# A change to a kernel

A Trainium2 kernel in Tile for eight cores. Each change is traced through the code before it is run; then its result is given, and at the end why.

## The inputs

From the reference program:

~~~python
D_MODEL = 1024
BATCH = 1
SEQ = 512
DEPTH = 1
N_HEADS = 8
HEAD_DIM = 64
ATTN_WIDTH = N_HEADS * HEAD_DIM
MOBA_BLOCK = 256
MOBA_TOPK = 3
Q_CHUNK = 128
SSM_GROUP = 16
SSM_GROUPS = 32
SSM_WIDTH = SSM_GROUP * SSM_GROUPS
SSM_STATE = 64
DT_MIN = 1e-3
DT_MAX = 1e-1
D_FF = 2816
EPS = 1e-6
IN_WIDTH = 3 * ATTN_WIDTH + SSM_WIDTH + 2 * D_MODEL
SPLIT_POINTS = (ATTN_WIDTH, 2 * ATTN_WIDTH, 3 * ATTN_WIDTH, 3 * ATTN_WIDTH + SSM_WIDTH,
                3 * ATTN_WIDTH + SSM_WIDTH + D_MODEL)
kernel_name = "hybrid_moba_s5_macaron"
_drawn_inputs = setup_float32
def setup_float32(seed: int = 0) -> dict:
    key = jax.random.key(0)
    ks = jax.random.split(key, 32)
    L = DEPTH
    f32 = jnp.float32
    def w(k, shape, fan_in):
        return jax.random.normal(k, shape, f32) * fan_in ** -0.5
    def gain(k, shape):
        return 1.0 + 0.02 * jax.random.normal(k, shape, f32)
    n = jnp.arange(SSM_STATE, dtype=f32)
    lam_re = -0.5 + 0.01 * jax.random.normal(ks[10], (L, SSM_GROUPS, SSM_STATE), f32)
    lam_im = math.pi * n + 0.01 * jax.random.normal(ks[11], (L, SSM_GROUPS, SSM_STATE), f32)
    log_dt = jax.random.uniform(ks[12], (L, SSM_GROUPS), f32, math.log(DT_MIN), math.log(DT_MAX))
    return {
        "x": jax.random.normal(ks[0], (BATCH, SEQ, D_MODEL), f32),
        "ffn1_norm": gain(ks[1], (L, D_MODEL)),
        "ffn1_w_gate": w(ks[2], (L, D_MODEL, D_FF), D_MODEL),
        "ffn1_w_up": w(ks[3], (L, D_MODEL, D_FF), D_MODEL),
        "ffn1_w_down": w(ks[4], (L, D_FF, D_MODEL), D_FF),
        "mix_norm": gain(ks[5], (L, D_MODEL)),
        "w_in": w(ks[6], (L, D_MODEL, IN_WIDTH), D_MODEL),
        "w_attn_up": w(ks[7], (L, ATTN_WIDTH, D_MODEL), ATTN_WIDTH),
        "ssm_lambda_re": lam_re,
        "ssm_lambda_im": lam_im,
        "ssm_log_dt": log_dt,
        "ssm_b_re": w(ks[13], (L, SSM_GROUPS, SSM_STATE, SSM_GROUP), 2 * SSM_GROUP),
        "ssm_b_im": w(ks[14], (L, SSM_GROUPS, SSM_STATE, SSM_GROUP), 2 * SSM_GROUP),
        "ssm_c_re": w(ks[15], (L, SSM_GROUPS, SSM_GROUP, SSM_STATE), 2 * SSM_STATE),
        "ssm_c_im": w(ks[16], (L, SSM_GROUPS, SSM_GROUP, SSM_STATE), 2 * SSM_STATE),
        "ssm_d": jax.random.normal(ks[17], (L, SSM_WIDTH), f32),
        "w_ssm_glu": w(ks[18], (L, SSM_WIDTH, 2 * D_MODEL), SSM_WIDTH),
        "w_out": w(ks[19], (L, D_MODEL, D_MODEL), D_MODEL),
        "ffn2_norm": gain(ks[20], (L, D_MODEL)),
        "ffn2_w_gate": w(ks[21], (L, D_MODEL, D_FF), D_MODEL),
        "ffn2_w_up": w(ks[22], (L, D_MODEL, D_FF), D_MODEL),
        "ffn2_w_down": w(ks[23], (L, D_FF, D_MODEL), D_FF),
        "final_norm": gain(ks[24], (D_MODEL,)),
    }
def setup_float32(seed=0):
    import zlib
    import numpy as np
    out = dict(_drawn_inputs(seed))
    spreads = {}
    factors = {'ffn1_norm': 6.06,
     'mix_norm': 8.0,
     'ssm_lambda_re': 64.0,
     'ssm_lambda_im': 42.76,
     'ssm_log_dt': 44.16,
     'ssm_b_re': 61.216,
     'ssm_b_im': 62.296,
     'ssm_c_re': 60.176,
     'ssm_c_im': 61.352,
     'ffn2_norm': 7.618,
     'final_norm': 8.142}
    for name, (base, spread) in spreads.items():
        noise = np.random.default_rng([zlib.crc32(name.encode()), seed]).standard_normal(out[name].shape)
        drawn = base * np.exp(spread * noise) if base else spread * noise
        out[name] = __import__('jax').numpy.asarray(drawn.astype(out[name].dtype))
    for name, factor in factors.items():
        out[name] = (out[name] * factor).astype(out[name].dtype)
    return out
def setup_inputs():
    return {k: jnp.asarray(v).astype(jnp.bfloat16) for k, v in setup_float32(0).items()}
~~~

## The kernel

This version passes the check below. Parts that the changes do not touch are left out, as marked.

~~~python
import math
import numpy as np
import ml_dtypes
import concourse.bass as bass
from concourse import mybir
from concourse.libnrt import CoreAddress, get_dma_mask_from_physical, logical_to_physical_core_id
ACT = mybir.ActivationFunctionType
ALU = mybir.AluOpType
AX = mybir.AxisListType
BF = mybir.dt.bfloat16
F32 = mybir.dt.float32
FH = mybir.dt.float16
# ... lines 13 to 19 left out
def input_shard_spec():
    return {
# ... lines 22 to 24 left out
        "ffn2_w_gate": (None, None, ALL8),
        "ffn2_w_up": (None, None, ALL8),
        "ffn2_w_down": (None, ALL8, None),
# ... lines 28 to 36 left out
def kernel(tc, ins, outs):
# ... lines 38 to 40 left out
    ident_np = np.eye(128, dtype=np.float32)
# ... lines 42 to 52 left out
    for h in range(8):
        sl = 2.0 ** -(h + 1)
        kb[h, 0] = sl * 256 * (s // 256)
        kb[h, 1] = sl * (s % 256)
        kb[h, 2:] = 1.0
# ... lines 58 to 68 stand in the diff
            nc.vector.tensor_scalar(b[:], v.bitcast(I32), 1, None, op0=ALU.logical_shift_right)
            nc.vector.tensor_scalar(o.bitcast(I32), b[:], -1.0, 1597463007.0, op0=ALU.mult, op1=ALU.add)
            a = wk.tile(shape, F32, name=name + "a")
            for _ in range(2):
                nc.vector.tensor_tensor(a[:], o, o, op=ALU.mult)
                nc.vector.scalar_tensor_tensor(a[:], a[:], -0.5, v, op0=ALU.mult, op1=ALU.mult)
                nc.vector.scalar_tensor_tensor(o, a[:], 1.5, o, op0=ALU.add, op1=ALU.mult)
        gn1_row = sp.tile([8, 128], BF, name="gn1_row")
        nc.scalar.dma_start(out=gn1_row[:], in_=ins["ffn1_norm"][0, :].rearrange("(k p) -> k p", p=128))
        ident_t = sp.tile([128, 128], BF, name="ident_t")
# ... lines 79 to 83 left out
        ident = ident_t[:]
        xr = sp.tile([128, 4, 1024], BF, name="xr", tag="t0")
        for hf in range(4):
            nc.sync.dma_start(
                out=xr[:, :, hf * 256:(hf + 1) * 256],
                in_=ins["x"][0, :, hf * 256:(hf + 1) * 256].rearrange("(t p) d -> p t d", p=128),
            )
        wg1 = wp.tile([128, 8, 352], BF, name="wg1", tag="wgt")
        wu1 = wp.tile([128, 8, 352], BF, name="wu1", tag="wut")
        g1v = ins["ffn1_w_gate"][0].rearrange("(k p) f -> p k f", p=128)
        u1v = ins["ffn1_w_up"][0].rearrange("(k p) f -> p k f", p=128)
# ... lines 95 to 99 left out
        cbf = sp.tile([128, 384], BF, name="cbf")
        nc.sync.dma_start(out=cbf[:], in_=cbf_d[:, :])
        xo = sp.tile([64, 1024], BF, name="xo")
        nc.sync.dma_start(out=xo[:], in_=ins["x"][0, bass.ds(pid * 64, 64), :])
        wd1 = wp.tile([128, 3, 1024], BF, name="wd1")
        nc.sync.dma_start(out=wd1[:, 0:2, :], in_=ins["ffn1_w_down"][0, 0:256, :].rearrange("(k p) d -> p k d", p=128))
        nc.sync.dma_start(out=wd1[0:96, 2, :], in_=ins["ffn1_w_down"][0, 256:352, :])
        lam = sp.tile([128, 2, 3], BF, name="lam")
        ldv = ins["ssm_log_dt"][0].rearrange("(a b) -> b a", b=2)
        for b in range(2):
            nc.gpsimd.dma_start(out=lam[b * 64:(b + 1) * 64, :, 2:3], in_=ldv[b, :].partition_broadcast(64).unsqueeze(2))
# ... lines 111 to 113 left out
        jd = cbf[:, 256:384]
# ... lines 115 to 123 left out
        def act_table(func):
            nc.scalar.activation(out=warm[:], in_=warm[:], func=func)
# ... lines 126 to 136 left out
        dld = sp.tile([128, 4], BF, name="dld")
# ... lines 138 to 149 left out
        ka = sp.tile([66, 512], FH, name="ka")
        nc.sync.dma_start(out=ka[64:66, :], in_=kb_d[bass.ds(pid, 1), 0:2, :].rearrange("o r s -> (o r) s"))
        nc.sync.dma_start(out=qa[64:66, :], in_=kb_d[0, 2:4, :])
        wau = wp.tile([128, 4, 1024], BF, name="wau")
        wgl = wp.tile([128, 4, 2048], BF, name="wgl")
        v4 = ins["w_attn_up"][0].rearrange("(r b p) f -> r b p f", b=4, p=16)
        for b in range(4):
            nc.sync.dma_start(out=wau[:, b, :], in_=v4[:, b])
        g4 = ins["w_ssm_glu"][0].rearrange("(r b p) f -> r b p f", b=4, p=16)
        for b in range(2):
            nc.sync.dma_start(out=wgl[:, b, :], in_=g4[:, b])
        wo = wp.tile([128, 8, 1024], BF, name="wo")
        wg2 = wp.tile([128, 8, 352], BF, name="wg2", tag="wgt")
        wu2 = wp.tile([128, 8, 352], BF, name="wu2", tag="wut")
        wd2 = wp.tile([128, 3, 1024], BF, name="wd2")
        identh = sp.tile([128, 128], FH, name="identh")
        nc.vector.tensor_copy(identh[:], ident)
        idxs = sp.tile([128, 128], BF, name="idxs")
        nc.vector.tensor_scalar(idxs[:], ident, XS, None, op0=ALU.mult)
        onesm = sp.tile([128, 128], BF, name="onesm")
# ... lines 170 to 182 left out
        pb = sp.tile([128, 2, 2, 240], FH, name="pb")
        nc.gpsimd.memset(pb[:], 0.0)
        gn = sp.tile([128, 24], F32, name="gn")
        g1x = sp.tile([128, 8], F32, name="g1x")
        ssx = sp.tile([128, 8], F32, name="ssx")
        rsx = sp.tile([128, 4], F32, name="rsx")
# ... lines 189 to 195 stand in the diff
        psg = psum([128, 8], BF)
        nc.tensor.transpose(psg[:], gn1_row[:], ident[0:8, 0:8])
        nc.vector.tensor_scalar(g1x[:], psg[:], XS, None, op0=ALU.mult)
        for k in range(1, 8):
            xtrans(k)
        for k in range(8):
            if k % 3 < 2:
                nc.vector.tensor_scalar(hT[:, k, :], pst[k][:], g1x[:, k:k + 1], None, op0=ALU.mult)
            else:
                nc.scalar.activation(out=hT[:, k, :], in_=pst[k][:], func=ACT.Copy, scale=g1x[:, k:k + 1])
        for t in range(4):
            for hf in range(2):
                junk = wk.tile([128, 512], BF, name="junk")
                xv = xr[:, t, hf * 512:(hf + 1) * 512]
                acc = ssx[:, 2 * t + hf:2 * t + hf + 1]
# ... lines 211 to 220 left out
        psgu = [psum([128, 512]) for _ in range(4)]
        for k in range(6):
            for f in range(2):
                for i, w in enumerate((wg1, wu1)):
                    nc.tensor.matmul(
                        psgu[2 * f + i][:], w[:, k, FO[f]:FO[f] + FT[f]], hT[:, k, :], start=(k == 0), stop=(k == 7)
                    )
        msx = sp.tile([128, 4], F32, name="msx")
        nc.vector.tensor_reduce(out=msx[:], in_=ssx[:].rearrange("p (t h) -> p t h", h=2), axis=AX.X, op=ALU.add)
        nc.vector.tensor_scalar(msx[:], msx[:], XS * XS / 1024.0, EPS * XS * XS, op0=ALU.mult, op1=ALU.add)
        rsqrt(rsx[:], msx[:], [128, 4], "rx")
        psrb = psum([128, 512])
        for t in range(4):
            nc.tensor.matmul(
                psrb[:, t * 128:(t + 1) * 128], rsx[:, t:t + 1].to_broadcast([128, 128]), identf, start=True, stop=True
            )
        rs0 = sp.tile([128, 512], F32, name="rs0")
        nc.scalar.copy(out=rs0[:], in_=psrb[:])
# ... lines 239 to 252 left out
        def reduce_angle(ang, shape, name):
            n = wk.tile(shape, F32, name=name + "n")
            nc.vector.tensor_scalar(n[:], ang, 1.0 / (2 * math.pi), MAGIC, op0=ALU.mult, op1=ALU.add)
            nc.vector.tensor_scalar(n[:], n[:], -MAGIC, None, op0=ALU.add)
            nc.vector.scalar_tensor_tensor(ang, n[:], -C1, ang, op0=ALU.mult, op1=ALU.add)
            nc.vector.scalar_tensor_tensor(ang, n[:], -C2, ang, op0=ALU.mult, op1=ALU.add)
        def sincos(ang, shape, sin_out, cos_out, name):
            m = wk.tile(shape, F32, name=name + "m")
            nc.vector.tensor_scalar(m[:], ang, math.pi / 2, -2 * math.pi, op0=ALU.is_gt, op1=ALU.mult)
            nc.vector.scalar_tensor_tensor(m[:], ang, math.pi / 2, m[:], op0=ALU.add, op1=ALU.add)
            nc.vector.tensor_scalar(m[:], m[:], PI, -PI, op0=ALU.min, op1=ALU.max)
            nc.scalar.activation(out=cos_out, in_=m[:], func=ACT.Sin)
            m2 = wk.tile(shape, F32, name=name + "m2")
            nc.vector.tensor_scalar(m2[:], ang, PI, -PI, op0=ALU.min, op1=ALU.max)
            nc.scalar.activation(out=sin_out, in_=m2[:], func=ACT.Sin)
# ... lines 268 to 270 left out
        jb = jramp.unsqueeze(1).to_broadcast(sh9)
        nc.vector.tensor_tensor(mg[:], lrdt[:].unsqueeze(2).to_broadcast(sh9), jb, op=ALU.mult)
        nc.scalar.activation(out=mg[:], in_=mg[:], func=ACT.Exp)
        nc.vector.tensor_tensor(ph[:], th[:].unsqueeze(2).to_broadcast(sh9), jb, op=ALU.mult)
# ... lines 275 to 277 left out
        nc.vector.tensor_tensor(
            an64[:], ph[:, :, 8:9].to_broadcast(sh64), cramp.unsqueeze(1).to_broadcast(sh64), op=ALU.mult
# ... lines 280 to 285 left out
        nc.vector.tensor_tensor(den[:], den[:], tq[:], op=ALU.add)
        nc.vector.reciprocal(den[:], den[:])
        act_table(ACT.Silu)
        ar = sp.tile(sh9, F32, name="ar")
        ai = sp.tile(sh9, F32, name="ai")
        sincos(ph[:], sh9, ai[:], ar[:], "s9")
# ... lines 292 to 298 stand in the diff
                    psgu[4 + i][0:FT[2], :], w[:, k, FO[2]:FO[2] + FT[2]], hT[:, k, :], start=(k == 0), stop=(k == 7)
                )
        for k in range(5, 8):
            for i, w in enumerate((wg1, wu1)):
                nc.tensor.matmul(
                    psgu[4 + i][0:FT[2], :], w[:, k, FO[2]:FO[2] + FT[2]], hT[:, k, :], start=(k == 0), stop=(k == 7)
                )
        act1 = sp.tile([128, 3, 512], FH, name="act1")
        def glu(n, pg, pu, rs, o):
            tg = wk.tile([128, 512], F32, name="tg")
            nc.vector.tensor_tensor(tg[0:n, :], pg[0:n, :], rs[0:n, :], op=ALU.mult)
            sg = wk.tile([128, 512], FH, name="sg")
            nc.scalar.activation(out=sg[0:n, :], in_=tg[0:n, :], func=ACT.Silu)
            tu = wk.tile([128, 512], FH, name="tu")
# ... lines 313 to 320 left out
        nc.gpsimd.tensor_scalar(nr[:], ar[:, :, 1], -1.0, None, op0=ALU.add)
# ... lines 322 to 325 left out
        nc.gpsimd.tensor_tensor(fr[:], fr[:], tq[:], op=ALU.add)
        nc.gpsimd.tensor_tensor(fi[:], fi[:], t3[:], op=ALU.subtract)
        nc.gpsimd.tensor_tensor(fr[:], fr[:], den[:], op=ALU.mult)
        nc.gpsimd.tensor_tensor(fi[:], fi[:], den[:], op=ALU.mult)
        def cmul(V, o_r, o_i, xr_, xi_, yr_, yi_, shape, name, neg=None):
            a1 = sp.tile(shape, F32, name="cm1" + name, tag="cm1" + name)
            a2 = sp.tile(shape, F32, name="cm2" + name, tag="cm2" + name)
            V.tensor_tensor(a1[:], xr_, yr_, op=ALU.mult)
            V.tensor_tensor(a2[:], xi_, yi_, op=ALU.mult)
            V.tensor_tensor(o_r, a1[:], a2[:], op=ALU.subtract)
            a3 = sp.tile(shape, F32, name="cm3" + name, tag="cm3" + name)
            a4 = sp.tile(shape, F32, name="cm4" + name, tag="cm4" + name)
# ... lines 338 to 354 left out
        glu(96, psgu[4], psgu[5], rs0, lambda v: act1[0:96, 2, :] if v == 0 else v[0:96, :])()
        psg2 = psum([128, 16], BF)
        nc.tensor.transpose(psg2[:], gn_row[:], ident[0:16, 0:16])
        nc.scalar.copy(out=gn[:, 8:24], in_=psg2[:])
        psc = psum([128, 2, 32], BF)
        for i in range(2):
            nc.tensor.transpose(psc[:, i, :], cld[:, i, :], ident[0:32, 0:32])
        cc_ = sp.tile([128, 2, 2, 16], F32, name="cc_")
        nc.scalar.copy(out=cc_[:].rearrange("p i a h -> p (i a h)"), in_=psc[:].rearrange("p i x -> p (i x)"))
        ccn = sp.tile([128, 2, 2, 16], F32, name="ccn")
        nc.scalar.mul(ccn[:], cc_[:], -1.0)
        pso = psum([128, 8, 64], BF)
        for k in range(8):
            nc.tensor.transpose(pso[:, k, :], xo[:, k * 128:(k + 1) * 128], ident[0:64, 0:64])
        xoT = sp.tile([128, 8, 64], BF, name="xoT")
        nc.scalar.copy(out=xoT[:], in_=pso[:])
        dec = sp.tile([128, 2, 2, 64], F32, name="dec")
        for a in range(2):
            nc.vector.tensor_copy(dec[:, a], mg[:, a:a + 1, 8:9].to_broadcast([128, 2, 64]))
        nc.vector.memset(dec[:, :, :, 0:1], 0.0)
        ab = sp.tile([128, 2, 2, 8, 16], FH, name="ab")
        ca = sp.tile([128, 2, 2, 9, 16], FH, name="ca")
        for a in range(2):
            s8 = [128, 8, 16]
            cmul(
                (nc.gpsimd if a == 0 else nc.vector), ab[:, a, 0], ab[:, a, 1],
                ar[:, a, 0:8].unsqueeze(2).to_broadcast(s8), ai[:, a, 0:8].unsqueeze(2).to_broadcast(s8),
                bb[:, 0, a].unsqueeze(1).to_broadcast(s8), bb[:, 1, a].unsqueeze(1).to_broadcast(s8), s8, "ab",
            )
            s9 = [128, 9, 16]
            cmul(
                nc.vector, ca[:, a, 0], ca[:, a, 1],
                ar[:, a, :].unsqueeze(2).to_broadcast(s9), ai[:, a, :].unsqueeze(2).to_broadcast(s9),
                cc_[:, 0, a].unsqueeze(1).to_broadcast(s9), cc_[:, 1, a].unsqueeze(1).to_broadcast(s9), s9, "ca", neg=(ccn[:, 0, a].unsqueeze(1).to_broadcast(s9), ccn[:, 1, a].unsqueeze(1).to_broadcast(s9)),
            )
        ys1 = [sp.tile([128, 8, 128], FH, name=f"ys1_{i}", tag=f"ys{i}") for i in range(4)]
        yr1 = [sp.tile([128, 8, 128], FH, name=f"yr1_{i}", tag=f"yr{i}") for i in range(4)]
        x1s = sp.tile([128, 8, 64], FH, name="x1s")
        x1g = [sp.tile([128, 128], FH, name=f"x1g_{i}") for i in range(4)]
        x1T = sp.tile([128, 4, 8, 128], FH, name="x1T", tag="t1")
# ... lines 395 to 401 stand in the diff
                    for f in fs:
                        nc.tensor.matmul(
                            psd[dl][:], wd1[0:FT[f], f, d0:d0 + 128], act1[0:FT[f], f, :], start=(f == 0), stop=(f == 2)
                        )
            for dl in range(4):
                o = ys1[hf * 2 + dl // 2][:, :, (dl % 2) * 64:(dl % 2 + 1) * 64]
                i_ = psd[dl][:].rearrange("p (s r) -> p s r", s=8)
                nc.scalar.copy(out=o, in_=i_)
            if hf == 1:
                act_table(ACT.Sqrt)
        with tc.collective(replica_groups=GROUPS, shared_outs=[y[:] for y in yr1], sems=4) as cc:
            for pc in range(4):
                inc = cc.remote_dma_broadcast_einops(
                    yr1[pc][:], ys1[pc][:], remote_sem=cc.sems[pc], rearrange="R p S f -> S p R f"
# ... lines 416 to 451 stand in the diff
            )
            for r in range(8):
                nc.tensor.matmul(psx[:], identh[:], yr1[pc][:, r, :], start=False, stop=(r == 7))
            p3 = psx[:].rearrange("p (k r) -> p k r", k=2)
            nc.vector.tensor_tensor(
                x1g[pc][:].rearrange("p (k r) -> p k r", k=2), p3,
                gn[:, 8 + pc * 2:10 + pc * 2].unsqueeze(2).to_broadcast([128, 2, 64]), op=ALU.mult,
            )
            sq = sp.tile([128, 128], BF, name=f"sq{pc}")
# ... lines 461 to 468 stand in the diff
        ss1 = sp.tile([128, 64], F32, name="ss1")
        nc.scalar.activation(out=ss1[:], in_=pss[:], func=ACT.Sqrt, bias=epst[:])
        nc.vector.reciprocal(rs1[:], ss1[:])
        act_table(ACT.Exp)
        with tc.collective(replica_groups=GROUPS, shared_outs=[x1T[:], rsa[:]], sems=5) as cc:
            for pc in range(4):
                inc = cc.remote_dma_broadcast_einops(
                    x1T[:, pc], x1g[pc][:], remote_sem=cc.sems[pc], repeat="R p f -> S p R f"
                )
                cc.wait_inc(cc.sems[pc], inc, acquire=[x1T[:, pc]])
# ... lines 479 to 494 stand in the diff
                for dl in range(2):
                    k = pc * 2 + dl
                    nc.tensor.matmul(
# ... lines 498 to 511 stand in the diff
        for g in range(4):
            for l in range(8):
                w0 = 112 - 16 * (7 - l)
                nc.tensor.matmul(
                    psV[:, g, :], selb[64:128, g, w0:w0 + 128], vu[64:128, l:512:8], start=(l == 0), stop=(l == 7)
                )
        vsb = sp.tile([128, 4, 64], FH, name="vsb")
        nc.scalar.copy(out=vsb[:], in_=psV[:])
        cats = sp.tile([128, 512], FH, name="cats")
        psS = {}
        nm = {}
        rsum = {}
        pt = {}
        pts = {}
        dg = {}
        def scores(t):
            kk = (t + 1) * 128
            psS[t] = psum([128, 512])
            nc.tensor.matmul(psS[t][:, 0:kk], qa[:, t * 128:(t + 1) * 128], ka[:, 0:kk], start=True, stop=False)
            nc.tensor.matmul(psS[t][:, kk - 128:kk], ident, mask, start=False, stop=True)
# ... lines 532 to 534 left out
            nc.vector.tensor_reduce(out=nm[t][:], in_=psS[t][:, 0:kk], axis=AX.X, op=ALU.max, negate=True)
        def expo(t):
            kk = (t + 1) * 128
            pt[t] = sp.tile([128, 512], FH, name=f"pt{t}")
# ... lines 539 to 547 stand in the diff
            for j in range(t + 1):
# ... lines 549 to 566 stand in the diff
            for i in range(2):
                nc.tensor.matmul(
# ... lines 569 to 580 stand in the diff
        expo(2)
        scores(1)
        scores(0)
        psv = psum([128, 4, 64], FH)
        for j in range(4):
            nc.tensor.transpose(psv[:, j, :], vu[0:64, j * 128:(j + 1) * 128], identh[0:64, 0:64])
        vs = sp.tile([128, 4, 64], FH, name="vs")
        nc.scalar.copy(out=vs[:], in_=psv[:])
        nc.vector.tensor_tensor(zz[:, :, 0], z1[:, :, 0], z2[:, :, 1], op=ALU.add)
# ... lines 590 to 616 stand in the diff
                    nc.tensor.matmul(
                        psY[b][:, a, 1:64], ca[b * 64:(b + 1) * 64, a, i, 1:9, :].rearrange("p j h -> p (j h)"),
                        st[b * 64:(b + 1) * 64, a, i, 0:63], start=False, stop=(i == 1), skip_group_check=True,
                    )
# ... lines 621 to 665 stand in the diff
                    nc.tensor.matmul(
                        ps_[:, m, :], w_[:, b, off + m * 128:off + (m + 1) * 128], cato[:, i, b, :],
                        start=(b == 0), stop=(b == 3),
                    )
        tG = sp.tile([128, 8, 64], FH, name="tG")
        m1 = sp.tile([128, 8, 64], FH, name="m1")
        m2 = sp.tile([128, 8, 64], FH, name="m2")
        mg2 = sp.tile([128, 8, 64], FH, name="mg2")
        psW = [psum([128, 2, 64]) for _ in range(4)]
        def wout(pc, ks):
            for k in ks:
                for m in range(2):
                    nc.tensor.matmul(
# ... lines 679 to 698 stand in the diff
        x2g = [sp.tile([128, 128], FH, name=f"x2g_{i}") for i in range(4)]
# ... lines 700 to 706 stand in the diff
            x2p = x2s[:, pc * 2:pc * 2 + 2, :]
            nc.vector.scalar_tensor_tensor(x2p, psW[pc][:], XS * 0.5, x1s[:, pc * 2:pc * 2 + 2, :], op0=ALU.mult, op1=ALU.add)
            nc.vector.tensor_tensor(
                x2g[pc][:].rearrange("p (k r) -> p k r", k=2), x2p,
                gn[:, 16 + pc * 2:18 + pc * 2].unsqueeze(2).to_broadcast([128, 2, 64]), op=ALU.mult,
            )
            sq = sp.tile([128, 128], BF, name=f"sqb{pc}")
            nc.scalar.activation(out=sq[:].rearrange("p (k r) -> p k r", k=2), in_=x2p, func=ACT.Square)
            sqs.append(sq)
        for pc in range(4):
            sqmm(pss2, pc)
        ss2 = sp.tile([128, 64], F32, name="ss2")
        nc.scalar.activation(out=ss2[:], in_=pss2[:], func=ACT.Sqrt, bias=epst[:])
        nc.vector.reciprocal(rs2[:], ss2[:])
        act_table(ACT.Silu)
        with tc.collective(replica_groups=GROUPS, shared_outs=[x2T[:], rsb[:]], sems=5) as cc:
            for pc in range(4):
                inc = cc.remote_dma_broadcast_einops(
                    x2T[:, pc], x2g[pc][:], remote_sem=cc.sems[pc], repeat="R p f -> S p R f"
                )
# ... lines 727 to 735 stand in the diff
                    nc.tensor.matmul(
# ... lines 737 to 742 stand in the diff
        gu2(0, range(4, 8))
        gu2(1, range(4, 8))
        gu2(2, range(8))
        for f in range(3):
            n = FT[f]
            glu(n, psgu[2 * f], psgu[2 * f + 1], rsbf, lambda v: (
# ... lines 749 to 768 stand in the diff
        def down(t, fs, psd):
            for f in fs:
                for dh in range(2):
                    nc.tensor.matmul(
                        psd[dh][:], act2[0:FT[f], f, t * 128:(t + 1) * 128], wd2[0:FT[f], f, dh * 512:(dh + 1) * 512],
                        start=(f == 0), stop=(f == 2),
                    )
        def evac(t, psd):
            nc.vector.tensor_copy(ys2[t][:, 0:512], psd[0][:])
            nc.scalar.copy(out=ys2[t][:, 512:1024], in_=psd[1][:])
        psd = {t: [psum([128, 512]) for _ in range(2)] for t in range(2)}
        for t in range(2):
            down(t, (0, 1), psd[t])
        for t in range(2):
            down(t, (2,), psd[t])
            evac(t, psd[t])
        for t in range(2, 4):
            psd[t] = [psum([128, 512]) for _ in range(2)]
            down(t, (0, 1, 2), psd[t])
            evac(t, psd[t])
        act_table(ACT.Sqrt)
        with tc.collective(replica_groups=GROUPS, shared_outs=[yr2[:]], sems=4) as cc:
            for t in range(4):
                inc = cc.remote_dma_broadcast_einops(
                    half(yr2, t), ys2[t][:], remote_sem=cc.sems[t], rearrange="R (S i) (j c) -> S (i j) R c",
                    sizes={"S": 8, "j": 4},
                )
                cc.wait_inc(cc.sems[t], inc, acquire=[half(yr2, t)])
# ... lines 797 to 803 stand in the diff
                nc.tensor.matmul(
                    psf[t][b:b + 64, (k % 2) * 128:(k % 2 + 1) * 128], xpf[:, t, k * 64:(k + 1) * 64], identh[:],
                    start=(k == 0), stop=False, skip_group_check=True,
                )
        def fin_sum(t):
            bs = slice((t % 2) * 64, (t % 2) * 64 + 64)
            for r in range(8):
                nc.tensor.matmul(
                    psf[t][bs, :], identh[bs, bs], half(yr2, t)[:, r, :], start=False, stop=(r == 7), skip_group_check=True
                )
            sqf = wk.tile([128, 256], BF, name="sqf")
            nc.scalar.activation(out=sqf[bs, :], in_=psf[t][bs, :], func=ACT.Square, accum_out=ssf[bs, t:t + 1])
        def fin_norm(t):
            bs = slice((t % 2) * 64, (t % 2) * 64 + 64)
            psn = psum([128, 1])
            nc.tensor.matmul(psn[bs, :], pairm[bs, bs], ssf[bs, t:t + 1], start=True, stop=True)
            nc.scalar.activation(out=msf[bs, t:t + 1], in_=psn[bs, :], func=ACT.Sqrt, bias=epst[bs, :])
            nc.vector.reciprocal(rsf[bs, t:t + 1], msf[bs, t:t + 1])
# ... lines 822 to 835 stand in the diff
                chip = [logical_to_physical_core_id(arm.logical - rank + r, arm.node_id_4) for r in range(8)]
                masks = [get_dma_mask_from_physical(c, chip[0]) for c in chip]
                root = CoreAddress.from_physical(chip[0])
                for t in range(4):
                    cc.remote_dma(
                        half(fina, t)[:, rank, :], half(fin, t), remote_sem=cc.sems[t], pid=root.pnc, routing_id=root.rid,
                        dma_engine_mask=masks[rank],
                    )
                    if rank == 0:
                        cc.wait_inc(cc.sems[t], sum(m.bit_count() for m in masks), acquire=[half(fina, t)])
        ov = out[0].rearrange("(r t i) (j c) -> t (i j) r c", r=8, t=4, j=4)
        for t in range(4):
            nc.sync.dma_start(out=ov[t], in_=half(fina, t))
~~~

## The check

Each version is built for the chip and then run in the instruction-level simulator with its race detector on. The run must end, and the outputs must be finite and agree with the reference within bounds. A version can fail by a data race, a semaphore race, a deadlock, NaN or inf, wrong values, a read of memory that it has not written, or a refusal by the build. The simulator fills memory that was never written with NaN and refuses most reads of bytes that still belong to an earlier tile. Tile gives a tile its slot at its first write; tiles of one tag take their slots in the order in which the code first writes them, while other ready work may be reordered; a deadlock over slots is found when the kernel is built.

## Change 1, to the kernel above

~~~diff
--- before.py
+++ after.py
@@ -58,11 +58,15 @@
     kb_d = nc.inline_tensor(kb.astype(np.float16), name="kb_tab")
     with tc.tile_pool(name="wp", bufs=1) as wp, tc.tile_pool(name="sp", bufs=1) as sp, tc.tile_pool(
         name="wk", bufs=2
-    ) as wk, tc.tile_pool(name="ps", bufs=8, space=bass.MemoryType.PSUM) as pp, tc.manual_schedule(
+    ) as wk, tc.tile_pool(name="ps", bufs=6, space=bass.MemoryType.PSUM) as pp, tc.tile_pool(
+        name="pg", bufs=2, space=bass.MemoryType.PSUM
+    ) as pgp, tc.manual_schedule(
         engines={mybir.EngineType.PE, mybir.EngineType.DVE, mybir.EngineType.Activation, mybir.EngineType.SP}
     ):
         def psum(shape, dtype=F32):
             return pp.tile(shape, dtype, name="ps", tag="ps")
+        def psum2(shape, dtype=F32):
+            return pgp.tile(shape, dtype, name="pg", tag="pg")
         I32 = mybir.dt.int32
         def rsqrt(o, v, shape, name):
             b = wk.tile(shape, I32, name=name + "b")
@@ -189,7 +193,7 @@
         hT = sp.tile([128, 8, 512], FH, name="hT", tag="t2")
         pst = {}
         def xtrans(k):
-            pst[k] = psum([128, 512], BF)
+            pst[k] = (psum if k < 6 else psum2)([128, 512], BF)
             for t in range(4):
                 nc.tensor.transpose(pst[k][:, t * 128:(t + 1) * 128], xr[:, t, k * 128:(k + 1) * 128], ident)
         xtrans(0)
@@ -292,7 +296,7 @@
         cosT = sp.tile(sh64, F32, name="cosT")
         sinT = sp.tile(sh64, F32, name="sinT")
         sincos(an64[:], sh64, sinT[:], cosT[:], "s64")
-        psgu += [psum([128, 512]) for _ in range(2)]
+        psgu += [psum2([128, 512]) for _ in range(2)]
         for k in range(5):
             for i, w in enumerate((wg1, wu1)):
                 nc.tensor.matmul(
@@ -395,7 +399,7 @@
         rs1 = sp.tile([128, 64], F32, name="rs1")
         rsa = sp.tile([128, 8, 64], F32, name="rsa")
         for hf in range(2):
-            psd = [psum([128, 512]) for _ in range(4)]
+            psd = [(psum2 if hf == 1 and dl < 2 else psum)([128, 512]) for dl in range(4)]
             for fs in (((0, 1), (2,)), ((0, 1, 2),))[hf]:
                 for dl in range(4):
                     d0 = (hf * 4 + dl) * 128
@@ -416,36 +420,38 @@
                 )
                 cc.wait_inc(cc.sems[pc], inc, acquire=[yr1[pc][:]])
         win = sp.tile([128, 2, 2, 128], FH, name="win")
-        psw = psum([128, 4, 128], FH)
-        for a in range(2):
-            for i in range(2):
-                nc.tensor.transpose(psw[:, a * 2 + i, :], ab[:, a, i].rearrange("p j h -> p (j h)"), identh[:])
-        nc.scalar.copy(out=win[:].rearrange("p a i x -> p (a i x)"), in_=psw[:].rearrange("p y x -> p (y x)"))
         dcol = sp.tile([128, 4], F32, name="dcol")
-        nc.vector.tensor_copy(dcol[:], dld[:])
         tsb = sp.tile([128, 4, 128], FH, name="tsb")
-        for g in range(4):
-            a, b = g // 2, g % 2
-            pstt = psum([128, 128])
-            n = 0
-            for l in range(8):
-                w0 = 112 - 16 * (7 - l)
+        def ssm_mats():
+            psw = psum2([128, 4, 128], FH)
+            for a in range(2):
                 for i in range(2):
-                    nc.tensor.matmul(
-                        pstt[:, l * 16:128], pb[b * 64:(b + 1) * 64, a, i, w0:w0 + 128],
-                        ca[b * 64:(b + 1) * 64, a, i, 0:8 - l, :].rearrange("p j h -> p (j h)"),
-                        start=(n == 0), stop=(n == 15),
-                    )
-                    n += 1
-            nc.vector.scalar_tensor_tensor(tsb[:, g, :], jd, dcol[:, g:g + 1], pstt[:], op0=ALU.mult, op1=ALU.add)
-        pss = psum([128, 64])
+                    nc.tensor.transpose(psw[:, a * 2 + i, :], ab[:, a, i].rearrange("p j h -> p (j h)"), identh[:])
+            nc.scalar.copy(out=win[:].rearrange("p a i x -> p (a i x)"), in_=psw[:].rearrange("p y x -> p (y x)"))
+            nc.vector.tensor_copy(dcol[:], dld[:])
+            for g in range(4):
+                a, b = g // 2, g % 2
+                pstt = psum([128, 128])
+                n = 0
+                for l in range(8):
+                    w0 = 112 - 16 * (7 - l)
+                    for i in range(2):
+                        nc.tensor.matmul(
+                            pstt[:, l * 16:128], pb[b * 64:(b + 1) * 64, a, i, w0:w0 + 128],
+                            ca[b * 64:(b + 1) * 64, a, i, 0:8 - l, :].rearrange("p j h -> p (j h)"),
+                            start=(n == 0), stop=(n == 15),
+                        )
+                        n += 1
+                nc.vector.scalar_tensor_tensor(tsb[:, g, :], jd, dcol[:, g:g + 1], pstt[:], op0=ALU.mult, op1=ALU.add)
+        pss = psum2([128, 64])
         sqs = []
         def sqmm(ps_, pc):
             for dl in range(2):
                 nc.tensor.matmul(
                     ps_[:], onesm[:], sqs[pc][:, dl * 64:(dl + 1) * 64], start=(pc == 0 and dl == 0), stop=(pc == 3 and dl == 1)
                 )
-        for pc in range(4):
+        x1v = {}
+        def x1sum(pc):
             psx = psum([128, 128])
             nc.tensor.matmul(
                 psx[:], idxs[:], xoT[:, pc * 2:pc * 2 + 2, :].rearrange("p k r -> p (k r)"), start=True, stop=False
@@ -461,8 +467,14 @@
             nc.scalar.activation(out=sq[:], in_=psx[:], func=ACT.Square)
             sqs.append(sq)
             nc.scalar.copy(out=x1s[:, pc * 2:pc * 2 + 2, :], in_=p3)
-            if pc:
-                sqmm(pss, pc - 1)
+        x1sum(0)
+        x1sum(1)
+        ssm_mats()
+        sqmm(pss, 0)
+        sqmm(pss, 1)
+        x1sum(2)
+        x1sum(3)
+        sqmm(pss, 2)
         sqmm(pss, 3)
         epst = sp.tile([128, 1], F32, name="epst")
         nc.gpsimd.memset(epst[:], EPS * XS * XS)
@@ -479,16 +491,19 @@
             inc = cc.remote_dma_broadcast_einops(rsa[:], rs1[:], remote_sem=cc.sems[4], repeat="R p f -> S p R f")
             cc.wait_inc(cc.sems[4], inc, acquire=[rsa[:]])
         gate = sp.tile([1, 128], F32, name="gate")
-        nc.sync.dma_start(out=gate[0:1, 0:64], in_=rsa[0:1, 7, :])
+        nc.sync.dma_start(out=gate[0:1, 0:64], in_=x1T[0:1, 2, 7, :].bitcast(F32))
         for b in range(2, 4):
             nc.sync.dma_start(out=wgl[:, b, :], in_=g4[:, b])
         wov = ins["w_out"][0].rearrange("(k p) f -> p k f", p=128)
-        for h in range(2):
-            nc.sync.dma_start(out=wo[:, h * 4:h * 4 + 4, :], in_=wov[:, h * 4:h * 4 + 4, :])
-        nc.sync.dma_start(out=wg2[:], in_=ins["ffn2_w_gate"][0].rearrange("(k p) f -> p k f", p=128))
-        nc.sync.dma_start(out=wu2[:], in_=ins["ffn2_w_up"][0].rearrange("(k p) f -> p k f", p=128))
+        for h in range(4):
+            nc.sync.dma_start(out=wo[:, h * 2:h * 2 + 2, :], in_=wov[:, h * 2:h * 2 + 2, :])
+        g2v = ins["ffn2_w_gate"][0].rearrange("(k p) f -> p k f", p=128)
+        u2v = ins["ffn2_w_up"][0].rearrange("(k p) f -> p k f", p=128)
+        for h in range(4):
+            nc.sync.dma_start(out=wg2[:, h * 2:h * 2 + 2, :], in_=g2v[:, h * 2:h * 2 + 2, :])
+            nc.sync.dma_start(out=wu2[:, h * 2:h * 2 + 2, :], in_=u2v[:, h * 2:h * 2 + 2, :])
         rsaf = rsa[:].rearrange("p s r -> p (s r)")
-        psp = [psum([128, 512]) for _ in range(4)]
+        psp = [(psum if i < 2 else psum2)([128, 512]) for i in range(4)]
         def proj(pc, qs):
             for q in qs:
                 c = (1, 0, 2, 3)[q]
@@ -498,14 +513,14 @@
                         psp[q][:], wi[:, k, c * 128:(c + 1) * 128], x1T[:, pc, :, dl * 64:(dl + 1) * 64],
                         start=(k == 0), stop=(k == 7),
                     )
-        for pc in range(3):
-            proj(pc, range(4))
-        proj(3, (0, 1, 2))
+        for pc in range(4):
+            proj(pc, (0, 1))
         psvu, psqk, psga, psgs = psp
         vu = sp.tile([128, 512], FH, name="vu")
         nc.vector.tensor_tensor(vu[:], psvu[:], rsaf, op=ALU.mult)
+        nc.vector.tensor_tensor(ka[0:64, :], psqk[64:128, :], rsaf[64:128, :], op=ALU.mult)
         nc.vector.scalar_tensor_tensor(qa[0:64, :], psqk[0:64, :], 0.125, rsaf[0:64, :], op0=ALU.mult, op1=ALU.mult)
-        nc.vector.tensor_tensor(ka[0:64, :], psqk[64:128, :], rsaf[64:128, :], op=ALU.mult)
+        proj(0, (2,))
         gts = sp.tile([128, 2, 512], FH, name="gts")
         gtm = [wk.tile([128, 512], FH, name="gtmp") for _ in range(2)]
         psV = psum([128, 4, 64])
@@ -539,9 +554,8 @@
             rsum[t] = sp.tile([128, 1], F32, name=f"rsum{t}")
             nc.scalar.activation(out=pt[t][:, 0:kk], in_=psS[t][:, 0:kk], func=ACT.Exp, bias=nm[t][:], accum_out=rsum[t][:])
         def diag(t):
-            nc.vector.reciprocal(rsum[t][:], rsum[t][:])
             dg[t] = sp.tile([128, 128], FH, name=f"dg{t}")
-            nc.vector.tensor_scalar(dg[t][:], ident, rsum[t][:], None, op0=ALU.mult)
+            nc.gpsimd.tensor_scalar(dg[t][:], ident, rsum[t][:], None, op0=ALU.divide)
         ptt = {}
         def ptrans(t):
             ptt[t] = psum([128, 512])
@@ -549,18 +563,27 @@
                 nc.tensor.matmul(
                     ptt[t][:, j * 128:(j + 1) * 128], pt[t][:, j * 128:(j + 1) * 128], dg[t][:], start=True, stop=True
                 )
-        def pevac(t):
+        def pevac(t, copy):
             pts[t] = sp.tile([128, 512], FH, name=f"pts{t}")
-            nc.scalar.copy(out=pts[t][:, 0:(t + 1) * 128], in_=ptt[t][:, 0:(t + 1) * 128])
+            copy(out=pts[t][:, 0:(t + 1) * 128], in_=ptt[t][:, 0:(t + 1) * 128])
         def pv(t):
             for j in range(t + 1):
                 nc.tensor.matmul(
                     pso2[:, t * 128:(t + 1) * 128], vs[:, j, :], pts[t][:, j * 128:(j + 1) * 128], start=(j == 0), stop=(j == t)
                 )
+        sh4 = [128, 2, 2, 64]
+        z1 = sp.tile(sh4, FH, name="z1")
+        z2 = sp.tile(sh4, FH, name="z2")
+        zz = sp.tile(sh4, FH, name="zz")
+        gg = sp.tile(sh4, FH, name="gg")
+        st = sp.tile(sh4, FH, name="st")
+        fl = "p a i c -> p (a i c)"
+        cosb = cosT[:].unsqueeze(2).to_broadcast(sh4)
+        sinb = sinT[:].unsqueeze(2).to_broadcast(sh4)
         scores(3)
         rowmax(3)
         expo(3)
-        proj(3, (3,))
+        proj(1, (2,))
         psX = psum([128, 2, 2, 64])
         for g in range(4):
             a, b = g // 2, g % 2
@@ -569,12 +592,6 @@
                     psX[b * 64:(b + 1) * 64, a, i, :], win[:, a, i, b * 64:(b + 1) * 64], vsb[:, g, :], start=True, stop=True
                 )
         scores(2)
-        sh4 = [128, 2, 2, 64]
-        z1 = sp.tile(sh4, F32, name="z1")
-        z2 = sp.tile(sh4, F32, name="z2")
-        zz = sp.tile(sh4, F32, name="zz")
-        cosb = cosT[:].unsqueeze(2).to_broadcast(sh4)
-        sinb = sinT[:].unsqueeze(2).to_broadcast(sh4)
         nc.vector.tensor_tensor(z1[:], psX[:], cosb, op=ALU.mult)
         nc.vector.tensor_tensor(z2[:], psX[:], sinb, op=ALU.mult)
         rowmax(2)
@@ -590,27 +607,33 @@
         nc.vector.tensor_tensor(zz[:, :, 1], z1[:, :, 1], z2[:, :, 0], op=ALU.subtract)
         rowmax(1)
         expo(1)
-        gg = sp.tile(sh4, F32, name="gg")
-        fl = "p a i c -> p (a i c)"
         nc.vector.tensor_tensor_scan(
             gg[:].rearrange(fl), dec[:].rearrange(fl), zz[:].rearrange(fl), 0.0, op0=ALU.mult, op1=ALU.add
         )
         rowmax(0)
         expo(0)
-        act_table(ACT.Gelu_apprx_tanh)
+        proj(2, (2,))
         diag(3)
-        nc.vector.tensor_tensor(z1[:], gg[:], cosb, op=ALU.mult)
-        nc.vector.tensor_tensor(z2[:], gg[:], sinb, op=ALU.mult)
-        diag(2)
-        st = sp.tile(sh4, FH, name="st")
-        nc.vector.tensor_tensor(st[:, :, 0], z1[:, :, 0], z2[:, :, 1], op=ALU.subtract)
-        nc.vector.tensor_tensor(st[:, :, 1], z1[:, :, 1], z2[:, :, 0], op=ALU.add)
         ptrans(3)
+        proj(3, (2,))
         psY = [psum([128, 2, 64]) for _ in range(2)]
         for g in range(4):
             nc.tensor.matmul(
                 psY[g % 2][:, g // 2, :], tsb[:, g, :], vsb[:, g, :], start=(g < 2), stop=False, skip_group_check=True
             )
+        act_table(ACT.Gelu_apprx_tanh)
+        pevac(3, nc.scalar.copy)
+        nc.vector.tensor_tensor(z1[:], gg[:], cosb, op=ALU.mult)
+        nc.vector.tensor_tensor(z2[:], gg[:], sinb, op=ALU.mult)
+        diag(2)
+        proj(0, (3,))
+        ptrans(2)
+        pevac(2, nc.scalar.copy)
+        nc.vector.tensor_tensor(st[:, :, 0], z1[:, :, 0], z2[:, :, 1], op=ALU.subtract)
+        nc.vector.tensor_tensor(st[:, :, 1], z1[:, :, 1], z2[:, :, 0], op=ALU.add)
+        proj(1, (3,))
+        diag(1)
+        ptrans(1)
         for a in range(2):
             for i in range(2):
                 for b in range(2):
@@ -621,45 +644,41 @@
         yg = sp.tile([128, 4, 64], FH, name="yg")
         for b in range(2):
             nc.scalar.activation(out=yg[:, b:4:2, :], in_=psY[b][:], func=ACT.Gelu_apprx_tanh)
-        ptrans(2)
-        diag(1)
-        ptrans(1)
+        nc.vector.tensor_tensor(gtm[0][:], psga[:], rsaf, op=ALU.mult)
+        nc.scalar.activation(out=gts[:, 0, :], in_=gtm[0][:], func=ACT.Tanh, scale=0.5)
+        proj(2, (3,))
         diag(0)
         ptrans(0)
-        pevac(3)
+        pevac(1, nc.vector.tensor_copy)
+        pevac(0, nc.vector.tensor_copy)
+        proj(3, (3,))
         psU = psum([128, 8, 64])
         for l in range(8):
             for g in range(4):
                 w0 = 48 - 16 * g
                 nc.tensor.matmul(psU[64:128, l, :], sel2[:, l, w0:w0 + 64], yg[:, g, :], start=(g == 0), stop=(g == 3))
-        nc.vector.tensor_copy(cats[64:128, :].rearrange("p (c l) -> p l c", l=8), psU[64:128, :, :])
-        for t in (2, 1, 0):
-            pevac(t)
         pso2 = psum([64, 512])
         for t in (3, 2, 1, 0):
             pv(t)
+        nc.vector.tensor_tensor(gtm[1][:], psgs[:], rsaf, op=ALU.mult)
+        nc.scalar.activation(out=gts[:, 1, :], in_=gtm[1][:], func=ACT.Tanh, scale=0.5)
+        nc.vector.tensor_copy(cats[64:128, :].rearrange("p (c l) -> p l c", l=8), psU[64:128, :, :])
         nc.scalar.copy(out=cats[0:64, :], in_=pso2[:])
-        for i, p_ in enumerate((psga, psgs)):
-            nc.vector.tensor_tensor(gtm[i][:], p_[:], rsaf, op=ALU.mult)
-            nc.scalar.activation(out=gts[:, i, :], in_=gtm[i][:], func=ACT.Tanh, scale=0.5)
         gto = sp.tile([128, 2, 8, 64], FH, name="gto")
         cato = sp.tile([128, 2, 4, 64], FH, name="cato")
         with tc.collective(replica_groups=GROUPS, shared_outs=[gto[:], cato[:]], sems=4) as cc:
-            for i in (1, 0):
+            for i in range(2):
+                inc = cc.remote_dma_broadcast_einops(
+                    gto[:, i], gts[:, i, :], remote_sem=cc.sems[i], rearrange="R p (S f) -> S p R f", sizes={"S": 8}
+                )
+                cc.wait_inc(cc.sems[i], inc, acquire=[gto[:, i]])
+            for i in (0, 1):
                 inc = cc.remote_dma_broadcast_einops(
                     cato[:, i], cats[i * 64:(i + 1) * 64, :], remote_sem=cc.sems[2 + i],
                     rearrange="R (b p) (S f) -> S (R p) b f", sizes={"S": 8, "b": 4},
                 )
                 cc.wait_inc(cc.sems[2 + i], inc, acquire=[cato[:, i]])
-            for i in range(2):
-                inc = cc.remote_dma_broadcast_einops(
-                    gto[:, i], gts[:, i, :], remote_sem=cc.sems[i], rearrange="R p (S f) -> S p R f", sizes={"S": 8}
-                )
-                cc.wait_inc(cc.sems[i], inc, acquire=[gto[:, i]])
-        nc.sync.dma_start(out=gate[0:1, 64:96], in_=cato[0:1, 0, 3, :].bitcast(F32))
-        nc.sync.dma_start(out=wd2[:, 0:2, :], in_=ins["ffn2_w_down"][0, 0:256, :].rearrange("(k p) d -> p k d", p=128))
-        nc.sync.dma_start(out=wd2[0:96, 2, :], in_=ins["ffn2_w_down"][0, 256:352, :])
-        psG, psVv, psA = psum([128, 8, 64]), psum([128, 8, 64]), psum([128, 8, 64])
+        psG, psVv, psA = psum([128, 8, 64]), psum([128, 8, 64]), psum2([128, 8, 64])
         def up(ps_, w_, off, i, ms):
             for m in ms:
                 for b in range(4):
@@ -679,20 +698,18 @@
                         psW[pc][:, m, :], wo[:, k, (pc * 2 + m) * 128:(pc * 2 + m + 1) * 128], mg2[:, k, :],
                         start=(k == 0 and m == 0), stop=(k == 7), skip_group_check=True,
                     )
-        up(psG, wgl, 1024, 1, range(8))
-        nc.scalar.activation(out=tG[:], in_=psG[:], func=ACT.Tanh, scale=0.5)
-        up(psVv, wgl, 0, 1, range(8))
+        up(psA, wau, 0, 0, range(8))
         nc.vector.tensor_scalar(m2[:], gto[:, 1], 0.5, 0.5, op0=ALU.mult, op1=ALU.add)
-        nc.vector.scalar_tensor_tensor(tG[:], tG[:], 1.0, m2[:], op0=ALU.add, op1=ALU.mult)
-        act_table(ACT.Sqrt)
-        for h in range(2):
-            up(psA, wau, 0, 0, range(h * 4, h * 4 + 4))
+        nc.vector.scalar_tensor_tensor(m1[:], gto[:, 0], 1.0, psA[:], op0=ALU.add, op1=ALU.mult)
         for h in range(2):
             hs = slice(h * 4, h * 4 + 4)
-            if h == 0:
-                nc.vector.tensor_tensor(m2[:], tG[:], psVv[:], op=ALU.mult)
-            nc.vector.scalar_tensor_tensor(m1[:, hs], gto[:, 0, hs], 1.0, psA[:, hs], op0=ALU.add, op1=ALU.mult)
-            nc.vector.tensor_tensor(mg2[:, hs], m1[:, hs], m2[:, hs], op=ALU.add)
+            up(psG, wgl, 1024, 1, range(h * 4, h * 4 + 4))
+            nc.scalar.activation(out=tG[:, hs], in_=psG[:, hs], func=ACT.Tanh, scale=0.5)
+            nc.vector.scalar_tensor_tensor(tG[:, hs], tG[:, hs], 1.0, m2[:, hs], op0=ALU.add, op1=ALU.mult)
+            up(psVv, wgl, 0, 1, range(h * 4, h * 4 + 4))
+            nc.vector.tensor_tensor(tG[:, hs], tG[:, hs], psVv[:, hs], op=ALU.mult)
+            nc.vector.tensor_tensor(mg2[:, hs], m1[:, hs], tG[:, hs], op=ALU.add)
+        act_table(ACT.Sqrt)
         for pc in range(4):
             wout(pc, range(4))
         x2s = sp.tile([128, 8, 64], FH, name="x2s")
@@ -700,7 +717,7 @@
         x2T = sp.tile([128, 4, 8, 128], FH, name="x2T", tag="t2")
         rs2 = sp.tile([128, 64], F32, name="rs2")
         rsb = sp.tile([128, 8, 64], F32, name="rsb")
-        pss2 = psum([128, 64])
+        pss2 = psum2([128, 64])
         sqs = []
         for pc in range(4):
             wout(pc, range(4, 8))
@@ -727,9 +744,12 @@
                 cc.wait_inc(cc.sems[pc], inc, acquire=[x2T[:, pc]])
             inc = cc.remote_dma_broadcast_einops(rsb[:], rs2[:], remote_sem=cc.sems[4], repeat="R p f -> S p R f")
             cc.wait_inc(cc.sems[4], inc, acquire=[rsb[:]])
+        nc.sync.dma_start(out=gate[0:1, 64:128], in_=x2T[0:1, 1, 7, :].bitcast(F32))
+        nc.sync.dma_start(out=wd2[:, 0:2, :], in_=ins["ffn2_w_down"][0, 0:256, :].rearrange("(k p) d -> p k d", p=128))
+        nc.sync.dma_start(out=wd2[0:96, 2, :], in_=ins["ffn2_w_down"][0, 256:352, :])
         rsbf = rsb[:].rearrange("p s r -> p (s r)")
         act2 = sp.tile([128, 3, 512], FH, name="act2")
-        psgu = [psum([128, 512]) for _ in range(6)]
+        psgu = [(psum if i < 4 else psum2)([128, 512]) for i in range(6)]
         def gu2(f, ks):
             for k in ks:
                 for i, w in enumerate((wg2, wu2)):
@@ -737,6 +757,14 @@
                         psgu[2 * f + i][0:FT[f], :], w[:, k, FO[f]:FO[f] + FT[f]],
                         x2T[:, k // 2, :, (k % 2) * 64:(k % 2 + 1) * 64], start=(k == 0), stop=(k == 7),
                     )
+        xpad = sp.tile([128, 4, 4, 129], FH, name="xpad")
+        nc.vector.memset(xpad[:], 0.0)
+        for h in range(2):
+            nc.vector.tensor_copy(
+                xpad[:, :, :, h * 64:h * 64 + 64:4], x2s[:].rearrange("p (j h) (t i) -> p h t j i", h=2, t=4)[:, h]
+            )
+        fina = sp.tile([128, 2, 8, 256], BF, name="fina", tag="t1")
+        nc.vector.memset(fina[:], 0.0)
         for pc in range(2):
             for f in range(2):
                 gu2(f, (2 * pc, 2 * pc + 1))
@@ -749,20 +777,12 @@
                 act2[0:n, f, :].rearrange("p (t s i) -> p s t i", t=4, s=8) if v == 0
                 else v[0:n, :].rearrange("p (s t i) -> p s t i", s=8, t=4)
             ))()
-        xpad = sp.tile([128, 4, 4, 129], FH, name="xpad")
-        nc.gpsimd.memset(xpad[:], 0.0)
-        for h in range(2):
-            nc.gpsimd.tensor_copy(
-                xpad[:, :, :, h * 64:h * 64 + 64:4], x2s[:].rearrange("p (j h) (t i) -> p h t j i", h=2, t=4)[:, h]
-            )
         xpf = xpad[:].rearrange("p t j x -> p t (j x)")
         gfin = sp.tile([128, 256], BF, name="gfin")
         for j in range(4):
             nc.sync.dma_start(out=gfin[j::4, :], in_=ins["final_norm"][j * 256:(j + 1) * 256].partition_broadcast(32))
         ys2 = [sp.tile([128, 1024], FH, name=f"ys2_{i}", tag=f"ys{i}") for i in range(4)]
         yr2 = sp.tile([128, 2, 8, 256], FH, name="yr2", tag="t0")
-        fina = sp.tile([128, 2, 8, 256], BF, name="fina", tag="t1")
-        nc.gpsimd.memset(fina[:], 0.0)
         fin = sp.tile([128, 2, 256], BF, name="fin")
         def half(tile, t):
             return tile[(t % 2) * 64:(t % 2) * 64 + 64, t // 2]
@@ -797,7 +817,7 @@
         ssf = sp.tile([128, 4], F32, name="ssf")
         msf = sp.tile([128, 4], F32, name="msf")
         rsf = sp.tile([128, 4], F32, name="rsf")
-        psf = [psum([128, 256]) for _ in range(4)]
+        psf = [(psum if t < 2 else psum2)([128, 256]) for t in range(4)]
         for t in range(4):
             b = (t % 2) * 64
             for k in range(8):
@@ -822,14 +842,10 @@
             nc.vector.scalar_tensor_tensor(
                 half(fin, t), psf[t][bs, :], rsf[bs, t:t + 1], gfin[bs, :], op0=ALU.mult, op1=ALU.mult
             )
-        fin_sum(0)
-        fin_sum(1)
-        fin_norm(0)
-        fin_sum(2)
-        fin_norm(1)
-        fin_sum(3)
-        fin_norm(2)
-        fin_norm(3)
+        for t in range(4):
+            fin_sum(t)
+        for t in range(4):
+            fin_norm(t)
         with tc.collective(replica_groups=GROUPS, shared_outs=[fina[:]], sems=4) as cc:
             for arm in tc.SwitchCoreId([mybir.EngineType.Pool]):
                 rank = arm.logical % 8
~~~

### Trace

1. Hunks in order.
- Pools: `ps` goes from 8 to 6 bufs; new pool `pg` has 2. One bank each, 8 in all.
- `xtrans`: `pst[6]`, `pst[7]` go to `pg`. `psgu[4:6]` go to `pg`. In ffn1 down, `hf == 1`, `dl` 0 and 1 go to `pg`.
- `ssm_mats()` wraps win/tsb and runs after `x1sum(1)`; `psw`, `pss` in `pg`; `sqmm` calls rearranged.
- `gate` reads `x1T[0:1, 2, 7, :]`; `wo`, `wg2`, `wu2` are loaded in quarters.
- `psp[2:4]` in `pg`; the projections for q 2 and 3 are spread through attention.
- `diag` moves to GpSimd with `ALU.divide`; `pevac` takes a copy function; `z1`, `z2`, `zz`, `gg` become FH.
- Gating: gto is sent before cato; `psA` in `pg`; the merge is rewritten in halves.
- `pss2` in `pg`; second gate and `wd2` loads follow the x2 gather; `psgu[4:6]` in `pg`; `xpad` and `fina` are filled on DVE earlier.
- `psf[2:4]` in `pg`; all `fin_sum`, then all `fin_norm`.

2. First `ps` writes: `pst[0]`, `psg`, `pst[1]` to `pst[4]` fill six slots. `pst[5]` is a seventh. Can it get a slot? `psg` has one reader, the `g1x` `tensor_scalar`, which stands before `for k in range(1, 8): xtrans(k)`. Its slot comes free. `pst[6]` and `pst[7]` fill `pg`; all `pst` are read into `hT` before `psgu`. Then `psgu[0:4]` and `psrb` make five `ps` tiles, and `psgu[4:6]` reuse `pg`. Lines 211-220, 239-252 and 338-354 are left out; any bank used there cannot be counted.

3. Down projection: `hf=0` takes four `ps`, copied out by `nc.scalar.copy`. `hf=1` takes two `pg`, free after `glu(96, psgu[4], psgu[5], ...)`, and two `ps`. No wait points forward.

4. x1 block: `psx` 0 and 1, then in `ssm_mats` `psw` (pg) and four `pstt` (ps). Each `psx` is read out inside `x1sum`, each `pstt` by its `scalar_tensor_tensor`. `pss` is first written at `sqmm(pss, 0)`, the second `pg` slot. The calls are 0, 1, 2, 3: start at pc 0, dl 0, stop at pc 3, dl 1. The Trainium skill's PSUM page says `first_mm` clears only its own bank's bits, so `psx` starts between these calls do not disturb `pss`. `sqs` is appended before each use. `win` and `tsb` are written before psX and psY read them.

5. Projections. Does any group miss a quarter? q 0 and 1 run for pc 0..3 before `vu`, `ka`, `qa`. q 2: `proj(0,(2,))`, `proj(1,(2,))` after `expo(3)`, `proj(2,(2,))` after `expo(0)`, `proj(3,(2,))` after `ptrans(3)`; the `gtm[0]` multiply follows. q 3: pc 0 after `diag(2)`, pc 1, pc 2, pc 3 before psU; the `gtm[1]` multiply follows. start falls at k 0 and stop at k 7, each in a bank of its own. Complete.

6. `ps` slots in attention: psvu, psqk, psV, psS3, psX, psS2 are six. psS1, psS0 and psv reuse psvu, psqk, psV, whose readers (`vu`, `ka`/`qa`, `vsb`) are earlier. ptt3, psY0 and psY1 need psS3, psX, psS2, freed by `expo(3)`, `z2`, `expo(2)`, all earlier. ptt2, ptt1 and ptt0 need psS1, psS0, psv, freed by `expo(1)`, `expo(0)`, the `vs` copy. At most ptt3, psY0, psY1, ptt2, ptt1, ptt0 are held: six, and `pevac(3)` has already run. psU and pso2 come after evacuations. With PE, DVE and ACT in code order, every slot wait points backwards, so no cycle forms.

7. `diag`: `nc.gpsimd.tensor_scalar(dg[t][:], ident, rsum[t][:], None, op0=ALU.divide)`. All operands are in SBUF, so GpSimd's lack of PSUM access is not met. `ident / rsum` gives 1/rsum on the diagonal and 0 elsewhere, rsum being a positive exp sum; the removed reciprocal in place has no other printed reader. The Trainium skill does not say whether this engine lists divide; this stays a small build risk. Can a collective on the same queue hold `dg` back in a cycle? The gto wait needs only gto sends from every core, which need gts and, by PE's code order, the `dg` that the `ptrans` calls ahead of its projections read; a cato wait follows its own send, which needs dg already computed. No cycle.

8. FH `z1` to `gg`. Overflow? `ssm_log_dt` is multiplied by 44.16: roughly -305 to -102 as drawn, so dt underflows to about 0. Presumably the left-out lines form angle and decay as lambda times dt; then `ar` is 1, `nr` 0, `bb` and psX about 0. FH loses little on such values. The scan has F32 `dec`, FH `zz`, FH output. Whether the builder counts a scan as low-precision accumulation is not shown; some risk remains.

9. `pevac(1, nc.vector.tensor_copy)` passes `out=`/`in_=`; columns 0:(t+1)*128 are exactly those `ptrans` wrote. `pts` is complete before `pv`.

10. Gate: `x1T[0:1, 2, 7, :]` is 128 FH, 64 F32 after bitcast, fitting `gate[0:1, 0:64]`; it is acquired by `cc.wait_inc(cc.sems[pc], inc, acquire=[x1T[:, pc]])`. The second gate writes columns 64:128 from acquired `x2T`. Disjoint. Quarters h*2:h*2+2 for h 0..3 cover all 8 k. `wd2` is still loaded before `down`.

11. Gating. `psA` needs a `pg` slot: psga was read by the `gtm[0]` multiply. psG, psVv and psW×4 are six `ps`, after psU and pso2 are copied to `cats`. Per half, ACT reads `psG[:, hs]` while PE may next write the other half of that bank; Tile orders a same-bank pair of two engines in one tensor. The h=1 starts clear bits, not data, and each m finishes b 0..3 before the next. Algebra: old (tanh+1)*m2*psVv + m1; the new `tG` product plus `m1` is equal. `cato` 0 and 1 keep sems 2 and 3, gto 0 and 1.

12. Tail. `fina` (t1) on DVE waits for x1T's readers, PE projections and the gate DMA, long before; its remote writes belong to the last collective. `xpad` reads `x2s`, written in the wout loop earlier on DVE. `pss2` takes psgs's slot; `psgu[4:6]` follow psA and pss2; `psf[2:4]` follow `psgu[4:6]` after glu 2. psf 0 and 1 plus each psn fit six. ssf, msf, rsf are indexed by t, so separating sums from norms overwrites nothing.

13. Weighing: no fault is found. The riskiest new access is the first write of the attention `ptt` tiles with six slots, closed by the earlier `expo` calls, `z2` and the `vs` copy. Residual risks are the builder's view of divide on GpSimd and of the FH scan. The forecast is a pass.

Verdict before the run: it passes the check (chance of passing: 82 in 100).

### Result

The version was refused by the build.

~~~text
AssertionError: tensor_scalar on nc.gpsimd: op0=divide and op1=bypass must each be one of bypass, add, subtract, mult, max, min, is_equal, is_gt, is_ge, is_le, is_lt, the Pool engine's TENSOR_SCALAR op set (neuron-cc: NCC_IXCG966 "Instruction engine check failed (Pool)"; a bit-vector op pair is a Vector-engine-only form there, NCC_IBIR766). not_equal and the bit-vector ops run on nc.vector.tensor_scalar; divide, pow, mod and abs_max on neither engine's tensor_scalar
~~~

## Trying a fix

The message refuses a `tensor_scalar` on `nc.gpsimd` with `op0=divide` and `op1=bypass`: divide is outside the Pool engine's set, and on neither engine's `tensor_scalar`. The one printed call with that pair is in `diag`, whose operator the change set to `ALU.divide` while dropping `nc.vector.reciprocal(rsum[t][:], rsum[t][:])`. Step 7 left this open as a small build risk. Moving the call back to `nc.vector` would not cure it. One repair is to supply 1/rsum before the product and multiply by it, mult being in the listed set. Restoring the reciprocal on the Vector engine does so and leaves the [128, 128] product on GpSimd, as the change intends. The other printed `nc.gpsimd.tensor_scalar`, for `nr`, uses add and is allowed.

~~~diff
--- before.py
+++ after.py
@@ -555,6 +555,7 @@
             nc.scalar.activation(out=pt[t][:, 0:kk], in_=psS[t][:, 0:kk], func=ACT.Exp, bias=nm[t][:], accum_out=rsum[t][:])
         def diag(t):
+            nc.vector.reciprocal(rsum[t][:], rsum[t][:])
             dg[t] = sp.tile([128, 128], FH, name=f"dg{t}")
-            nc.gpsimd.tensor_scalar(dg[t][:], ident, rsum[t][:], None, op0=ALU.divide)
+            nc.gpsimd.tensor_scalar(dg[t][:], ident, rsum[t][:], None, op0=ALU.mult)
         ptt = {}
         def ptrans(t):
~~~

Both instructions use accepted operators, and the diagonal is again 1/rsum. Each reciprocal follows its `expo` in code order, so Vector waits backwards, and `dg` is ready before its `ptrans` through the tracked dependency. No tile is added; `rsum` is overwritten in place with no other printed reader. What remains is what the refusal hid: the FH scan, the six-slot pool where lines are left out, and the reordered sends. The traced slot order makes a pass the likelier outcome. Chance of passing: 83 in 100.

The patched version passed the check.

The run confirms that the patched version builds and passes in the simulator, though it was not run on a chip. The patch cures the fault: both operators are now accepted, and the product stays on GpSimd. It gives up the removal of the reciprocal from the Vector engine's work. The reciprocal could also stand in `expo(t)`, right after the `Exp` activation that fills `rsum[t]`.

## Why change 1 failed

The deciding rule, which the build's message gives, is that the operator of a `tensor_scalar` must be in the set that the engine running it accepts for that instruction, wherever its operands lie. Before the change `diag` kept to that rule: `nc.vector.reciprocal` made the inverse and a `tensor_scalar` on `nc.vector` multiplied by it. The refusal comes from the builder's check of the operator, so no program is made.

The trace in hindsight. Step 7 went wrong. It quoted the very line, checked that the operands lie in SBUF and that the arithmetic is right, and then left the operator as "a small build risk". Whether GpSimd accepts divide was the deciding question, and it was left open while the forecast was a pass.

The printed code gave a hint: `den` is inverted by `nc.vector.reciprocal(den[:], den[:])` before GpSimd multiplies by it, and the other printed GpSimd arithmetic calls use add, subtract and mult. No printed line uses `ALU.divide` before this change. That pattern is no proof of the rule, but it set the new operator apart.

Step 13 then ranked the PSUM slots of `ptt` as the riskiest access, above the one new operator. The patched version keeps the FH scan that step 8 doubted, so that doubt was not a fault under this check.

To carry over. When a change fuses a reciprocal and a multiply into one `tensor_scalar` with divide, check the operator against the engine's TENSOR_SCALAR set as well as the operands' memories; by the message, divide is refused in `tensor_scalar` on both GpSimd and the vector engine.
